# A change to a kernel

A Trainium2 kernel in raw Bass. Each change is traced through the code before it is run; then its result is given, and at the end why.

## The inputs

From the reference program:

~~~python
D_MODEL = 1024
BATCH = 1
SEQ = 512
DEPTH = 2
N_MIXERS = 2
N_LAYERS_A = (DEPTH + 1) // 2
N_LAYERS_B = DEPTH // 2
FOX_HEADS = 16
FOX_HEAD_DIM = D_MODEL // FOX_HEADS
Q_BLOCK = 128
FOX_IN = 4 * D_MODEL + FOX_HEADS
RET_HEADS = 4
RET_QK_DIM = D_MODEL // RET_HEADS
RET_V_DIM = 2 * D_MODEL // RET_HEADS
RET_CHUNK = 128
RET_IN = 2 * RET_HEADS * RET_QK_DIM + 2 * RET_HEADS * RET_V_DIM
N_GROUPS = 4
EXPERTS_PER_GROUP = 8
N_EXPERTS = N_GROUPS * EXPERTS_PER_GROUP
TOP_K = 2
EXPERT_FF = D_MODEL // 2
MOE_BLOCK = 128
EPS = 1e-6
NEG_INF = -1e30
ROPE_BASE = 10000.0
F32 = jnp.float32
GRID_W = 64
CTX_LEN = 256
ROPE_THETA = 10000.0
NORM_EPS = 1e-6
HEAD_DIM = 64
A_HEADS = 8
A_KV_HEADS = 2
A_WINDOW = 128
A_BLOCK = 128
B_HEADS = 8
B_Q_LORA = 384
B_KV_LORA = 256
B_NOPE = 64
B_ROPE = 32
B_V = 64
B_BLOCK = 128
C_HEADS = 16
C_KH = 8
C_KW = 16
A_WIDTH = A_HEADS * HEAD_DIM
A_KV_WIDTH = A_KV_HEADS * HEAD_DIM
B_WIDTH = B_HEADS * B_V
AB_MIX = A_WIDTH + B_WIDTH
def setup_inputs(seed=0):
    out = dict(first_inputs(seed))
    for name, value in second_inputs(seed + 1).items():
        if name != "x":
            out[name + "_2"] = value
    return out
def setup_inputs(seed=0):
    import zlib
    import numpy as np
    out = dict(_drawn_inputs(seed))
    spreads = {}
    factors = {'ret_gn_gain': 5.112,
     'norm_mix': 3.351,
     'router_group_b': 4.847,
     'router_expert_b': 5.041,
     'norm_final': 2.852,
     'ctx_2': 2.843,
     'ada_b_2': 7.329,
     'norm_g_2': 8.0,
     'a_sink_2': 8.0,
     'b_q_norm_g_2': 8.0,
     'b_w_uq_2': 4.763,
     'b_kv_norm_g_2': 8.0,
     'c_rpb_2': 7.887}
    for name, (base, spread) in spreads.items():
        noise = np.random.default_rng([zlib.crc32(name.encode()), seed]).standard_normal(out[name].shape)
        drawn = base * np.exp(spread * noise) if base else spread * noise
        out[name] = __import__('jax').numpy.asarray(drawn.astype(out[name].dtype))
    for name, factor in factors.items():
        out[name] = (out[name] * factor).astype(out[name].dtype)
    return out
~~~

## The kernel

This version passes the check below. Parts that the changes do not touch are left out, as marked.

~~~python
from contextlib import ExitStack
import numpy as np
import concourse.bass as bass
from concourse import mybir
F32 = mybir.dt.float32
U32 = mybir.dt.uint32
ALU = mybir.AluOpType
ACT = mybir.ActivationFunctionType
AXX = mybir.AxisListType.X
P = 128
D = 1024
KC = D // P
SEQ, CTX = 512, 256
NT, NCT = SEQ // P, CTX // P
NTA = NT + NCT
BANK = 512
EPS = 1e-6
NEG = -1e30
FOX_H, DH = 16, 64
# ... lines 20 to 34 left out
LATE = 2
C_ID, C_CAUSAL, C_ANTI, C_ONES, C_BEFORE = 0, 128, 256, 384, 512
# ... lines 37 to 66 left out
        for at, fn in ((at_cos, np.cos), (at_sin, np.sin)):
# ... lines 68 to 80 left out
    for at, name in ((V_MIX, "norm_mix"), (V_FFN, "norm_ffn"), (V_NG, "norm_g_2"), (V_C, "c_2"), (V_CC, "c_ctx_2"),
                     (V_GN, "ret_gn_gain"), (V_BQ, "b_q_norm_g_2"), (V_BKV, "b_kv_norm_g_2"), (V_END, "ada_b_2")):
# ... lines 83 to 90 left out
    at = GRID - 1 - n // 2
    wide[:, :, at:at + n] = rpb
    return np.stack([wide[:, :, GRID - 1 - q:2 * GRID - 1 - q] for q in range(GRID)], 1)
def build(nc, io):
    ctx = ExitStack()
    with ctx:
        def sb(name, shape, dt=F32):
            return ctx.enter_context(nc.sbuf_tensor(name, shape, dt))
# ... lines 99 to 103 left out
        def dram(name, shape):
            return nc.dram_tensor(name, shape, F32, kind="Internal").ap()
        H = sb("H", [P, NT, D])
        HC = sb("HC", [P, NCT, D])
        XT = sb("XT", [P, KC, NTA * P])
# ... lines 109 to 111 left out
        modc = sb("modc", [P, 2, 24, 2])
# ... lines 113 to 130 left out
        psum = ctx.enter_context(nc.psum_tensor("psum", [P, 8 * BANK], F32))
# ... lines 132 to 134 left out
        ident = cst[:, C_ID:C_ID + P]
        ones = cst[:, C_ONES:C_ONES + P]
        def bank(i, n=BANK, p=P):
            return psum[0:p, i * BANK:i * BANK + n]
        def region(at, *shape):
            n = int(np.prod(shape))
            assert at + n <= arena_f, (at, shape)
            v = arena[:, at:at + n]
            names = "abcd"[:len(shape)]
            if len(shape) == 1:
                return v
            return v.rearrange(f"p ({' '.join(names)}) -> p {' '.join(names)}",
                               **{m: s for m, s in zip(names, shape)})
        class Count:
            def __init__(self, name):
                self.sem, self.n = sem(name), 0
            def on(self, ins):
                self.n += 1
                ins.then_inc(self.sem, 1)
# ... lines 154 to 163 left out
            def add(cls, *pieces):
                u = len(cls.units)
                cls.units.append(pieces)
                cls.per[u % RING] += 16 * len(pieces)
                cls.value.append(cls.per[u % RING])
                return u
# ... lines 170 to 176 left out
            def load(cls, sp, u):
                if u >= RING:
                    sp.wait_ge(*cls.freed[u - RING])
                for at, k, n, src in cls.units[u]:
                    sp.dma_start(cls.view(u, at, k, n), src.rearrange("(k p) n -> p k n", p=P))\
                        .then_inc(w_ready[u % RING], 16)
# ... lines 183 to 192 left out
            def inline(self):
                timeline.remove(self)
                return self
            def s(self, name):
                return sem(f"{self.kind or self.tag}_{name}")
            def at(self, name):
                return sum(x.totals().get(name, 0) for x in self.earlier)
            def till(self, name, k):
                return self.s(name), self.at(name) + k
            def pe(self, pe): pass
# ... lines 203 to 205 left out
            def sp(self, sp): pass
        class Start(Stage):
            ZERO = rt[:, 0:8, :].rearrange("p a b -> p (a b)")
            def act(self, act):
                act.dma_start(cols[:, 0:V_END], io["vectors"][:, 0:V_END]).then_inc(self.s("vec"), 16)
                act.dma_start(adab[:, :], io["vectors"][:, V_END:V_END + 48]).then_inc(self.s("vec"), 16)
                act.dma_start(sinkb[:, :], io["vectors"][:, V_END + 48:V_END + 56]).then_inc(self.s("vec"), 16)
# ... lines 213 to 222 left out
            def sp(self, sp):
                for t in range(NT):
                    sp.dma_start(H[:, t, :], io["x"][0, t * P:(t + 1) * P, :]).then_inc(self.s(f"rows{t}"), 16)
                    if t == 0:
                        sp.dma_start(cst[:, :], io["consts"]).then_inc(self.s("const"), 16)
        def clear_blocks(sp):
            sp.dma_start(HC[:, :, :], io["ctx_2"][0].rearrange("(t p) d -> p t d", p=P)).then_inc(sem("start_context"), 16)
# ... lines 230 to 305 left out
            def pe(self, pe):
                pe.wait_ge(self.s("rows_a"), self.at("rows_a") + self.totals()["rows_a"])
                if self.side > 1:
                    pe.wait_ge(self.s("rows_v"), self.at("rows_v") + self.totals()["rows_v"])
                for c in range(self.chunks):
                    for t in range(self.tiles):
                        i = pe.transpose(bank(c % 8)[:, t * P:(t + 1) * P], self.scaled[:, t, c * P:(c + 1) * P], ident)
                    i.then_inc(self.s("turned"), 1)
        QUARTERS = (0, 0), (0, 1), (1, 0), (1, 1)
        class RawNorm(Stage):
# ... lines 316 to 333 left out
            def pe(self, pe):
                for g in range(2):
                    self.rows_there(pe, g)
                    for c in range(KC):
                        for t in range(2):
                            i = pe.transpose(bank(4 * g + c // 2)[:, c % 2 * 2 * P + t * P:c % 2 * 2 * P + (t + 1) * P],
                                             self.row(2 * g + t)[:, c * P:(c + 1) * P], ident)
                        if c % 2:
                            i.then_inc(self.s("turned"), 1)
                for g in range(2):
                    pe.wait_ge(self.s("rstd"), self.at("rstd") + g + 1)
                    pe.wait_ge(self.s("rows_a"), self.at("rows_a") + 3 + g)
                    pe.matmul(bank(2 + g, 2 * P), ones, self.DIAG[:, g, :], start=True, stop=True).then_inc(self.s("spread"), 1)
# ... lines 347 to 365 left out
            def diagonals(self, dve, r):
                for g in range(2):
                    dve.tensor_tensor(self.DIAG[:, g, :].rearrange("p (t n) -> p t n", t=2), ident.unsqueeze(1).broadcast_to([P, 2, P]),
                                      r[:, 2 * g:2 * g + 2].unsqueeze(2).broadcast_to([P, 2, P]), ALU.mult).then_inc(self.s("rstd"), 1)
# ... lines 370 to 416 left out
        class Products(Stage):
# ... lines 418 to 422 left out
            gate = None
# ... lines 424 to 431 left out
            def job(self, eng, fill, take, units=(), release=(), n_banks=1, after=(), scratch=False, onto=None, needs=()):
# ... lines 433 to 438 left out
                else:
                    bs = [self.on[(self.banks + i) % self.width] for i in range(n_banks)]
                    self.banks += n_banks
                j = dict(eng=eng, fill=fill, take=take, units=units, banks=bs, release=release,
                         k=self.count[eng], scratch=scratch, index=self.fills, needs=needs, filled=(),
                         after=[*after, *(self.holder[b] for b in bs if b in self.holder)])
                for b in bs:
                    self.holder[b] = j
                self.jobs.append(j)
                return j
            def side(self, eng, take, units=(), filled=(), needs=()):
                self.count[eng] += 1
                j = dict(eng=eng, fill=None, take=take, units=units, banks=(), k=self.count[eng], scratch=False,
                         needs=needs, filled=filled, after=())
                self.jobs.append(j)
                return j
            def taken(self, eng, j):
                eng.wait_ge(self.s("taken_" + j["eng"]), self.at("taken_" + j["eng"]) + j["k"])
            def pe(self, pe, first=0, last=None):
                for j in self.jobs[first:last]:
                    if not j["fill"]:
                        continue
                    for a in j["after"]:
                        self.taken(pe, a)
                    for u in j["units"]:
                        self.weights.wait(pe, u)
                    i = j["fill"](pe, [bank(b) for b in j["banks"]])
                    i.then_inc(self.s("filled"), 1)
            def all_taken(self, eng):
                for who in "va":
                    eng.wait_ge(self.s("taken_" + who), self.at("taken_" + who) + self.count[who])
            def drains(self, eng, who, first=0, last=None):
                for j in self.jobs[first:last]:
                    if j["eng"] == who:
                        if j["fill"]:
                            eng.wait_ge(self.s("filled"), self.at("filled") + j["index"])
                        else:
                            for u in j["units"]:
                                self.weights.wait(eng, u)
                        for f in j["filled"]:
                            eng.wait_ge(self.s("filled"), self.at("filled") + f["index"])
                        for n in j["needs"]:
                            self.taken(eng, n)
                        if j["scratch"] and j["k"] > 1:
                            eng.wait_ge(self.s("taken_" + who), self.at("taken_" + who) + j["k"] - 1)
                        j["take"](eng, [bank(b) for b in j["banks"]]).then_inc(self.s("taken_" + who), 1)
            def pool_sums(self, pool):
                if self.count["p"]:
                    self.drains(pool, "p")
                    pool.wait_ge(self.s("taken_p"), self.at("taken_p") + self.count["p"])
            def dve(self, dve):
                self.drains(dve, "v")
            def act(self, act):
                self.drains(act, "a")
            def pool(self, pool):
                self.drains(pool, "p")
        def mm_T(u, at, k, n, cols_, x, tok, ntok, weights=Weights):
            def fill(pe, ps):
                w = weights.view(u, at, k, n)
                for c in range(k):
                    i = pe.matmul(ps[0][0:cols_[1] - cols_[0], 0:ntok], w[:, c, cols_[0]:cols_[1]],
                                  x[:, c, tok:tok + ntok], start=(c == 0), stop=(c == k - 1))
                return i
            return fill
        def mm_R(u, at, k, n, c0, width, x, t, weights=Weights):
            def fill(pe, ps):
                w = weights.view(u, at, k, n)
                for c in range(k):
                    i = pe.matmul(ps[0][:, 0:width], x[:, c, t * P:(t + 1) * P], w[:, c, c0:c0 + width],
                                  start=(c == 0), stop=(c == k - 1))
                return i
            return fill
        def turn(srcs):
            def fill(pe, ps):
                for n, s in enumerate(srcs):
                    w = s.shape[-1]
                    i = pe.transpose(ps[0][0:w, n * P:(n + 1) * P], s, ident)
                return i
            return fill
        def copy_out(side, dst, scale=None):
            def take(eng, ps):
# ... lines 520 to 528 left out
        def act_out(dst, func):
            def take(eng, ps):
# ... lines 531 to 545 left out
        class Sevens:
# ... lines 547 to 550 left out
            def quarter(self, h, s):
# ... lines 552 to 555 left out
            def token_sum(self, n):
# ... lines 557 to 559 left out
                needs = {2: (1,), 4: (2,)}.get(n, ())
# ... lines 561 to 565 left out
            def weight_sums(self, u, tokens=False, eng="v"):
# ... lines 567 to 573 left out
                self.t2 = self.p.side(eng, lambda dve, ps: dve.tensor_tensor(self.T2, w(1, 1), self.T1, ALU.subtract), units=(u,),
                                      filled=[self.last["p6"]] if "p6" in self.last else [],
                                      needs=[self.t1, *([self.last["t4"]] if "t4" in self.last else [])])
# ... lines 577 to 580 left out
            def fill(self, A, B, tokens_first, onto=False):
                def fill(pe, ps):
                    for i in range(2):
                        for c in range(4):
                            x, w = (A[:, c, i * P:(i + 1) * P], B[:, c, :]) if tokens_first else (B[:, c, i * P:(i + 1) * P], A[:, c, :])
                            m = pe.matmul(ps[0][:, 2 * P * i:2 * P * (i + 1)], x, w, start=(not onto and i == 0 and c == 0), stop=(c == 3),
                                          skip_group_check=True)
                    return m
                return fill
            def unit(self, u, tokens_first, out=None, scale=None, func=None, then=None, lead=False, hook=None, post=None, early=None, when=None):
# ... lines 591 to 605 left out
                def taker(s, m, plus):
                    if hook:
                        return lambda dve, ps: hook(dve, s, m, view(ps), plus)
                    def take(dve, ps):
# ... lines 610 to 631 left out
                gate = p.gate if lead else None
                def gated_fill(n, fill):
                    def gated(pe, ps):
                        pe.wait_ge(*gate[n])
# ... lines 636 to 642 left out
                p6 = p.job("v", self.fill(S[1], self.T2, tokens_first), lambda dve, ps: added(self.U2, view(ps), self.P1)(dve),
                           after=[self.t2, *([self.sums[2]] if 2 in self.sums else [])], needs=[p1, *was("c12", "c21")])
                if not lead:
                    p2 = second()
                t4 = p.side("v", lambda dve, ps: dve.tensor_tensor(w(1, 0), w(1, 0), self.T2, ALU.subtract), filled=[p2], needs=[self.t2])
                p7 = p.job("v", self.fill(S[2], w(0, 1), tokens_first), lambda dve, ps: added(self.U3, view(ps), self.U2)(dve),
                           after=[self.t3, *([self.sums[3]] if 3 in self.sums else [])], needs=[p6, *was("c22")])
# ... lines 650 to 657 left out
                c12 = p.job("v", self.fill(S[3], w(1, 1), tokens_first, True), taker(0, 1, self.U2), onto=p5, units=(u,), release=(1,),
                            after=[self.sums[4]] if 4 in self.sums else [], needs=[p6], scratch=bool(hook))
# ... lines 660 to 665 left out
        class OutProj(Stage):
# ... lines 667 to 680 left out
            def jobs(self):
# ... lines 682 to 686 left out
            def pe(self, pe):
                Weights.wait(pe, self.u)
# ... lines 689 to 700 left out
            def spread(self, pe, g):
                pe.wait_ge(self.s("diag"), self.at("diag") + g + 1)
                if g:
                    pe.wait_ge(self.s("gate"), self.at("gate") + g)
# ... lines 705 to 709 left out
            def dve(self, dve):
                for g in self.gates():
                    if g:
                        dve.wait_ge(self.s("gate"), self.at("gate") + g)
# ... lines 714 to 716 left out
                for n, (t, half) in enumerate(self.jobs()):
# ... lines 718 to 723 left out
                    if half == 0 and t in (0, NT):
                        dve.wait_ge(self.s("gate"), self.at("gate") + 1 + t // NT)
# ... lines 726 to 729 left out
            def pool(self, pool):
                if self.layer is None:
                    return
                for n, (t, half) in enumerate(self.jobs()):
                    dst = self.row(t)[:, half * BANK:(half + 1) * BANK]
                    pool.wait_ge(self.s("added"), self.at("added") + n + 1)
                    pool.tensor_tensor(dst, self.tmp[:, n % 2, :], dst, ALU.add).then_inc(self.s("summed"), 1)
            def act(self, act):
                for g in self.gates():
                    act.wait_ge(self.s("spread"), self.at("spread") + g + 1)
                    act.activation(self.gate[:, g, :], psum[:, 6 * BANK:8 * BANK], ACT.Copy).then_inc(self.s("gate"), 1)
        class Attend(Stage):
            kind = "attend"
# ... lines 743 to 748 stand in the diff
                self.P = region(0, 4, 768)
                self.PT = region(3072, 2, 2, 6, P)
                self.parts, self.unit, self.first, self.pairs = [], [], [0], []
                self.more(heads, nq, window, scores, keys, v, out)
            def more(self, heads, nq, window, scores, keys, v, out):
                self.parts.append((window, scores, keys, v, out, nq))
                k = len(self.parts) - 1
                for pair in range(heads // 2):
                    self.pairs.append((k, pair, len(self.unit)))
                    for r in range(2 * nq):
                        self.unit.append((k, 2 * pair + r % 2, r // 2))
# ... lines 760 to 778 left out
            def steps(self):
                return range(self.units + self.LAG + 3)
# ... lines 781 to 783 left out
            def pe(self, pe):
                for n in self.steps():
                    if n < self.units:
                        if n >= self.depth:
                            pe.wait_ge(self.s("exp"), self.at("exp") + n - self.depth + 1)
                        k, h, i = self.unit[n]
                        masks = self.add(i) if self.add and self.masks_on_pe else []
                        for c0, c1, lhsT, rhs in self.parts[k][1](h, i):
                            here = [a for a in masks if c0 <= a[0] < c1]
                            ins = pe.matmul(self.s_at(n, c0, c1), lhsT, rhs, start=True, stop=True)
                            for m0, m1, mask in here:
                                ins = pe.matmul(self.s_at(n, m0, m1), ident, mask, start=False, stop=True,
                                                skip_group_check=True)
                        ins.then_inc(self.s("scored"), 1)
                    u = n - self.LAG
                    if 0 <= u < self.units:
# ... lines 800 to 805 stand in the diff
                    earlier = [g[0] for w in (u - 1, u - 2) if w >= 0 for g in self.groups(w) if g[1] == b]
                    if earlier:
                        pe.wait_ge(self.s("pt"), self.at("pt") + earlier[0] + 1)
                    for j in range(k):
                        i = pe.transpose(bank(b)[:, j * P:(j + 1) * P], self.P[:, u % 4, (k0 + j) * P:(k0 + j + 1) * P], ident)
                    i.then_inc(self.s("turned"), 1)
            def weigh(self, pe, m):
# ... lines 813 to 823 stand in the diff
                for n in self.steps():
                    u = n - self.LAG
                    if 0 <= u < self.units:
                        m = u // 2
                        if m >= 2:
                            act.wait_ge(self.s("weighed"), self.at("weighed") + m - 1)
                        for item, b, k0, k in self.groups(u):
                            act.wait_ge(self.s("turned"), self.at("turned") + item + 1)
                            act.activation(self.PT[:, m % 2, u % 2, k0:k0 + k, :],
                                           bank(b)[:, 0:k * P].rearrange("p (k q) -> p k q", k=k), ACT.Copy)\
                                .then_inc(self.s("pt"), 1)
                    if n < self.units:
                        h = self.unit[n][1]
                        self.before_exp(act, n)
                        act.wait_ge(self.s("max"), self.at("max") + n + 1)
                        if n >= 4:
                            act.wait_ge(self.s("turned"), self.at("turned") + self.first[n - 3])
                        lo, hi = self.window(n)
                        if self.sink:
# ... lines 843 to 848 stand in the diff
                k, h, i = self.unit[n]
                adds = self.add(i) if self.add and not self.masks_on_pe and k == 0 else []
                for c0, c1, a in adds:
                    ins = dve.tensor_tensor(self.s_at(n, c0, c1), self.s_at(n, c0, c1), a, ALU.add)
                if adds:
                    dve_step.then(dve, ins)
                ins = dve.tensor_reduce(sm[:, 0, n:n + 1], self.s_at(n, *self.window(n)), AXX, ALU.max, negate=True)
                if self.sink:
                    dve_step.then(dve, ins)
                    ins = dve.tensor_tensor(sm[:, 0, n:n + 1], sm[:, 0, n:n + 1], self.nsink[:, h:h + 1], ALU.min)
                return ins
            def dve(self, dve):
                ends = {(self.pairs + [(0, 0, self.units)])[p + 1][2]: p for p in range(len(self.pairs))}
                for n in self.steps():
# ... lines 863 to 866 left out
                        self.normalise(dve, n - 1)
                    u = n - self.LAG - 1
                    if u in ends:
                        p = ends[u]
# ... lines 871 to 877 stand in the diff
                rs = sm[:, 1, n:n + 1]
                if self.sink:
                    dve_step.then(dve, dve.tensor_tensor(rs, rs, sm[:, 3, n:n + 1], ALU.add))
                dve_step.then(dve, dve.reciprocal(sm[:, 2, n:n + 1], rs))
                p = self.P[:, n % 4, 0:hi - lo]
                dve.tensor_scalar(p, p, sm[:, 2, n:n + 1], None, ALU.mult).then_inc(self.s("norm"), 1)
        class Sinks(Attend):
            def maximum(self, dve, n):
                k, h, i = self.unit[n]
# ... lines 887 to 899 left out
        def seven_proj(tag, halves, w, layer):
            p = Products(tag)
            us = [Weights.add((0, KC, BANK, w[:, BANK * b:BANK * (b + 1)])) for b in range(2)]
            use_units(p, *us)
            GATE, DIAG, TMP = region(0, D), region(1024, KC, P), region(2048, 4, 2, 256)
            sevens = Sevens([region(12288 + 1024 * a, 4, 256) for a in range(4)], region(4096, 4, 256), region(5120, 4, 256), halves).begin(p)
            def diagonals(dve, ps):
                for c in range(KC):
                    i = dve.tensor_scalar(DIAG[:, c, :], ident, modc[:, layer, 16 + c, 0:1], None, ALU.mult)
                return i
            laid = p.side("v", diagonals)
            gate = []
            def spread_gate():
                for half in range(2):
                    def fill(pe, ps, half=half):
                        for c in range(4):
                            i = pe.matmul(ps[0][:, c * P:(c + 1) * P], ones, DIAG[:, half * 4 + c, :], start=(c == 0), stop=(c == 3),
                                          skip_group_check=True)
                        return i
# ... lines 919 to 922 left out
            for b in range(2):
                def gated(dve, s, m, sums, plus, b=b):
# ... lines 925 to 929 left out
                    if plus is not None:
                        dve_step.then(dve, dve.tensor_tensor(tmp, sums, plus, ALU.add))
                        sums = tmp
# ... lines 933 to 938 left out
                def add(s, m, made, b=b):
                    if b and s != m:
                        return
                    dst = place_of(b, s, m)
                    added[b, s, m] = p.side("p", lambda pool, ps: pool.tensor_tensor(dst, TMP[:, 2 * s + m], dst, ALU.add), needs=[made])
# ... lines 944 to 947 left out
        class LastProj(OutProj):
            Y, G, JUNK = region(4096, NT, D), region(8192, D), region(9216, D)
            def act(self, act):
                act.dma_start(self.G, io["final_g_2"].partition_broadcast(P)).then_inc(sem("last_gain"), 16)
                super().act(act)
                for t in range(NT):
# ... lines 954 to 956 left out
                    act.activation(self.JUNK, H[:, t, :], ACT.Square, accum_out=st[:, 0, t:t + 1]).then_inc(sem("last_squared"), 1)
            def sp(self, sp):
                Weights.load(sp, self.unit)
                for t in range(NT):
                    sp.wait_ge(sem("last_made"), t + 1)
                    sp.dma_start(io["out"][0, t * P:(t + 1) * P, :], self.Y[:, t, :]).then_inc(sem("last_stored"), 16)
                sp.wait_ge(sem("last_stored"), 16 * NT)
            def made(self, dve, t):
# ... lines 965 to 968 left out
                dve.scalar_tensor_tensor(self.Y[:, t, :], H[:, t, :], r, self.G, ALU.mult, ALU.mult).then_inc(sem("last_made"), 1)
# ... lines 970 to 986 left out
        class RouteProj(OutProj):
# ... lines 988 to 1041 left out
            def pe(self, pe):
                if self.ready:
                    pe.wait_ge(*self.ready)
                Weights.wait(pe, self.u)
# ... lines 1046 to 1086 left out
            def act(self, act):
# ... lines 1088 to 1097 left out
                def scale(g):
                    act.wait_ge(*self.n("rstd", g + 1))
                    act.wait_ge(*self.n("squared", 2 * g + 2))
                    for t in range(2 * g, 2 * g + 2):
                        act.activation(self.rows[:, t, :], H[:, t, :], ACT.Copy, scale=st[:, 3, t:t + 1]).then_inc(self.r("rowed"), 1)
# ... lines 1103 to 1121 left out
            A = rt[:, 2:4, :].rearrange("p k (t e) -> p k t e", t=NT)
# ... lines 1123 to 1214 left out
                def add(n):
                    t, half = self.jobs()[n]
                    dst = H[:, t, half * BANK:(half + 1) * BANK]
                    dve.wait_ge(self.s("filled"), self.at("filled") + n + 1)
                    dve.tensor_tensor(dst, bank(self.bank0 + n % 4), dst, ALU.add).then_inc(self.s("added"), 1)
# ... lines 1220 to 1320 left out
            def add(cls, *pieces):
                u = len(cls.units)
                cls.units.append(pieces)
                cls.per[u % 2] += 16 * len(pieces)
                cls.value.append(cls.per[u % 2])
                return u
# ... lines 1327 to 1333 left out
            def load(cls, pool, u):
                if u >= 2:
                    pool.wait_ge(*cls.freed[u - 2])
                for at, k, n, src in cls.units[u]:
                    pool.dma_start(cls.view(u, at, k, n), src.rearrange("(k p) n -> p k n", p=P)).then_inc(cls.loaded[u % 2], 16)
# ... lines 1339 to 1356 left out
        class ContextLane(Stage):
# ... lines 1358 to 1377 left out
            def norm_act(self, act, rows, junk):
                act_step.then(act, act.activation(junk, HC[:, 0, :], ACT.Square, accum_out=s2[:, 0, 0:1]))
                act.activation(junk, HC[:, 1, :], ACT.Square, accum_out=s2[:, 0, 1:2]).then_inc(self.norm.s("squares"), 1)
                act.wait_ge(*self.norm.till("rstd", 1))
                act.activation(rows[:, 0, :], HC[:, 0, :], ACT.Copy, scale=s2[:, 3, 0:1]).then_inc(self.norm.s("rows_a"), 1)
# ... lines 1383 to 1416 left out
        class ContextMixing(ContextLane):
            W0 = ContextLane.W0
            ZT, QA = region(W0, KC, CTX), region(W0 + 2048, 4, CTX)
            KA, VA = region(W0 + 3072, CTX), region(W0 + 3328, NCT, P)
            CQT, CKVT, VB = region(W0 + 3584, 3, CTX), region(W0 + 4352, 2, CTX), region(W0 + 4864, NCT, 256)
            PX, PTX = region(W0 + 5376, 2, NCT, CTX), region(W0 + 6400, 2, NCT, CTX)
            KR = region(W0 + 7424, CTX)
            CQ, CKV = (region(W0 + 7680, Q_LORA), region(W0 + 4352, Q_LORA)), region(W0 + 4864, NCT, KV_LORA)
            ROWS, JUNK = region(W0 + 2048, NCT, D), region(W0 + 4096, D)
# ... lines 1426 to 1429 left out
            def jobs(self):
                w = io["ab_in_w_2"][0]
                X, CW = self.XC, ContextWeights
# ... lines 1433 to 1552 left out
            def steps(self, e, part):
                if 11 <= e < 21:
                    return [(e - 11, 0, 8)] if part else []
                if 24 <= e < 27:
                    return [(8 + 2 * (e - 24) + part, 8, 12)]
                if 28 <= e < 31:
                    return [(12 + 2 * (e - 28) + part, 12, 16)]
                return []
# ... lines 1561 to 1719 left out
        class ContextValues(ContextLane):
            W0 = ContextLane.W0
            ZT, GATE, DIAG = region(W0, KC, CTX), region(W0 + 2048, D), region(W0 + 3072, KC, P)
            TMP, ROWS, JUNK = region(W0 + 4096, 2, 256), region(W0 + 4608, NCT, D), region(W0 + 6656, D)
# ... lines 1724 to 1758 left out
            def pe(self, pe, e, part):
                if not part:
                    return
                if e == 5:
                    pe.wait_ge(self.s("fetched"), 16)
                self.out.pe(pe, *in_share(e, 5, 13, 10))
                if e == 14:
                    self.out.all_taken(pe)
                    self.norm_pe(pe, self.ROWS)
                if e == 15:
                    self.normed(pe)
                self.last.pe(pe, *in_share(e, 15, 27, 16))
# ... lines 1771 to 1842 left out
            def s(self, name):
                return sem(f"{self.tag if name[:2] == 'x_' else self.kind}_{name}")
# ... lines 1845 to 2139 left out
        class CombineNorm(RawNorm):
            JUNK = region(3 * NT * D, D)
# ... lines 2142 to 2164 left out
        class CombineNorms(RawNorm):
            Z = region(2 * NT * D, NT, D)
            G, JUNK = HC[:, 0, :], region(13312, D)
# ... lines 2168 to 2217 left out
            def sp(self, sp):
                for u in self.us:
                    Weights.load(sp, u)
                if not self.half:
                    clear_blocks(sp)
# ... lines 2223 to 2257 left out
        def use_units(stage, *us):
            def sp(eng):
                for u in us:
                    Weights.load(eng, u)
            stage.sp = sp
# ... lines 2263 to 2290 left out
            def fill(pe, ps):
                w = Weights.view(unit, 0, KC, 512)
                for c in range(KC):
                    for g in range(4):
                        i = pe.matmul(ps[0][32 * g:32 * g + 32, 0:P], cmod[:, c, :], w[:, c, g * P:(g + 1) * P],
                                      start=(c == 0), stop=(c == KC - 1))
                return i
# ... lines 2298 to 2308 left out
        def fox():
            QT, KT = region(12288, 8, SEQ), region(16384, 8, SEQ)
            V, GT = region(20480, NT, 512), region(22528, 4, SEQ)
# ... lines 2312 to 2316 left out
            def small(pool):
                pool.dma_start(wr[:, :, 0:FOX_H], w[:, 4 * D:4 * D + FOX_H].rearrange("(c p) g -> p c g", p=P)).then_inc(sem("forget_w"), 16)
                pool.dma_start(bf[0:FOX_H], io["fox_b_f"][0].unsqueeze(1)).then_inc(sem("forget_w"), 16)
# ... lines 2320 to 2323 left out
            for g in range(2):
# ... lines 2325 to 2334 left out
                def forget(p=p):
                    def fill(pe, ps):
                        pe.wait_ge(*p.gate[3])
                        for k in range(KC):
                            i = pe.matmul(ps[0][0:FOX_H, :], wr[:, k, 0:FOX_H], XT[:, k, 0:SEQ], start=(k == 0), stop=(k == KC - 1))
                        return i
# ... lines 2341 to 2364 left out
        def place(tag):
            return next(k for k, stage in enumerate(timeline) if stage.tag == tag)
# ... lines 2367 to 2379 left out
        R_SUM, R_COS, R_SIN = (region(15360 + 512 * a, 2, 256) for a in range(3))
        R_BN, R_MV = region(24000, NT, 6), region(24064, NT, 2)
        class Retain(Stage):
# ... lines 2383 to 2388 left out
            def sp(self, sp):
                self.inner.sp(sp)
# ... lines 2391 to 2409 left out
            def dve(self, dve):
# ... lines 2411 to 2414 left out
                self.inner.drains(dve, "v", 0, self.lead)
# ... lines 2416 to 2425 left out
                self.inner.drains(dve, "v", self.lead, self.first)
                for c in range(0, 4, 2):
                    i = self.take(dve, c)
                i.then_inc(self.s("laid"), 1)
                self.inner.drains(dve, "v", self.first)
# ... lines 2431 to 2442 left out
            def act(self, act):
                roots(self, act, NT)
                self.inner.drains(act, "a", 0, self.first)
                for c in range(1, 4, 2):
                    i = self.take(act, c)
                i.then_inc(self.s("laid"), 1)
                self.inner.drains(act, "a", self.first)
# ... lines 2450 to 2532 left out
        def tok_T(p, us, at, k, n, cs, x, dst, take_of, eng, ctx_too=True, release=False):
# ... lines 2534 to 2538 left out
        ZT_A, ZT_B = region(9216, 4, SEQ), region(24000, 4, SEQ)
        def mixer_a():
            QT, KT = region(12288, 8, SEQ), region(18432, 2, SEQ)
            V, ZT = region(19968, NTA, P), ZT_A
            QR, KR, TMP = region(0, NT, 512), region(2048, NT, P), region(2560, 4, 256)
            QSUM = region(17408, 2, 256)
# ... lines 2545 to 2623 left out
        class LoraNorms(Stage):
# ... lines 2625 to 2635 left out
            def act(self, act):
                for i, (k, t) in enumerate(self.items):
# ... lines 2638 to 2641 left out
                    if t == NT - 1:
                        ins = act.nop()
                        ins.then_inc(self.s("squares"), 1)
# ... lines 2645 to 2649 left out
            JUNK = region(8704, 512)
# ... lines 2651 to 2666 left out
            def pe(self, pe):
                self.p.all_taken(pe)
                for i, (k, c) in enumerate(self.places()):
                    pe.wait_ge(self.s("scaled"), NT * (k + 1))
                    src, dst, gain = self.target(i)
                    rows = self.sides[k][0]
                    for t in range(NT):
                        ins = pe.transpose(src[:, t * P:(t + 1) * P], rows[:, t, c * P:(c + 1) * P], ident)
                    ins.then_inc(self.s("turned"), 1)
        class LoraProducts(Products):
            norms, latents, rest = None, None, 0
            def pe(self, pe):
                super().pe(pe)
                self.norms.pe(pe)
            def act(self, act):
                self.drains(act, "a", 0, self.rest)
                self.norms.act(act)
                self.drains(act, "a", self.rest)
                self.norms.out_act(act)
            def dve(self, dve):
                self.drains(dve, "v", 0, self.rest)
                self.norms.dve(dve)
                self.drains(dve, "v", self.rest)
                self.norms.out_dve(dve)
        def mixer_b():
            cqT, ckvT, KR = region(12288, 3, NTA * P), region(14592, 2, NTA * P), region(16128, NTA, B_ROPE)
            QT, KT = region(16320, 4, NTA * P), region(19392, 4, NTA * P)
            V = region(22464, NTA, 256)
            CQ, CKV = region(4608, NTA, Q_LORA), region(6912, NTA, KV_LORA)
            TMP = region(8448, 4, 64)
# ... lines 2697 to 2705 left out
            for t in range(NT):
                s = "va"[t % 2]
                latents[0].append(p.job(s, mm_R(u1, 0, KC, 384, 0, 384, XT, t), copy_out(s, CQ[:, t, :]), units=(u1,),
                                        release=(1,) if t == NT - 1 else ()))
# ... lines 2710 to 2712 left out
            for t in range(NT):
                def take(dve, ps, t=t):
# ... lines 2715 to 2720 left out
                latents[1].append(p.job("v", mm_R(u2, 0, KC, 288, 0, 288, XT, t), take, units=(u2,),
                                        release=(1,) if t == NT - 1 else (), scratch=True))
# ... lines 2723 to 2725 left out
            QR, KRW = region(0, 2, 4, B_QK), region(768, 2, 4, B_QK)
            TQ = region(1536, 4, 64)
            scale = B_QK ** -0.5
            for g in range(2):
# ... lines 2730 to 2739 left out
                for t in range(NT):
# ... lines 2741 to 2754 left out
                    for which, fill, take, buf, dst, sc in (
                            (0, mm_R(uq, 0, 3, 384, 0, 384, cqT, t), takeq, QR, QT, scale),
                            (1, mm_R(uq, 1152, 2, 512, 0, 512, ckvT, t), takek, KRW, KT, None)):
                        made = p.job("v", fill, take, units=(uq,), release=(1,) if which and t == NT - 1 else (),
                                     after=[turned[which][t % 2]] if turned[which][t % 2] else [], scratch=True)
                        def later(t=t, buf=buf, dst=dst, sc=sc, made=made):
                            def take(eng, ps):
# ... lines 2762 to 2773 left out
        class Neighbours(Attend):
            table = 1
            TT = region(22528, 2, 2, 14, GRID)
            def load(self, pool, h):
                for j0, p0 in ((1, 0), (0, GRID)):
                    pool.dma_start(self.TT[p0:p0 + GRID, h // 2 % 2, h % 2], io["bands"][self.h0 + h, :, j0:j0 + 14, :])\
                        .then_inc(self.s(f"bias{h // 2 % 2}"), 16)
            def maximum(self, dve, n):
                seg, h, i = self.unit[n]
# ... lines 2783 to 2785 left out
                at = (6 - 2 * i) * GRID
                m, x = sm[:, 0, n:n + 1], self.s_at(n, P, P + SEQ)
                dve_step.then(dve, dve.tensor_reduce(m, self.s_at(n, P + SEQ, P + SEQ + CTX), AXX, ALU.max))
# ... lines 2789 to 2799 stand in the diff
                    pool.wait_ge(self.s(s), self.at(s) + 64 * (h // 4 + 1))
                    pool.tensor_tensor(x, x, cst[:, C_WIN:C_WIN + GRID].unsqueeze(1).broadcast_to([P, 14, GRID]), ALU.add)\
                        .then_inc(self.s("banded"), 1)
        class BandProducts(FetchingProducts):
            neighbours = None
            def pool(self, pool):
                for h in range(4):
                    self.neighbours.load(pool, h)
                super().pool(pool)
                self.neighbours.band(pool, range(4))
        def mixer_c():
            w = io["c_in_w_2"][0]
# ... lines 2812 to 2818 stand in the diff
                us = [Weights.add((0, KC, 512, w[:, D * i + 512 * g:D * i + 512 * (g + 1)])) for i in range(4)]
                use_units(p, *us)
                if g:
                    p.slack = {(e, "pool"): 1 for e in ("pe", "act", "dve")}
                rows = lambda hh: slice(hh * DH, (hh + 1) * DH)
                def queries(s, m, QT=QT):
                    return [(QT[half, hh, 2 * m:2 * m + 2, 256 * s:256 * (s + 1)], lambda x, hh=hh: x[rows(hh)])
                            for hh in range(2) for half in (slice(0, DH), slice(DH, P))]
# ... lines 2827 to 2838 left out
                sevens.begin(p).weight_sums(us[0], tokens=(g == 0), eng="v")
                sevens.unit(us[0], False, queries, scale=DH ** -0.5, then=lambda: sevens.weight_sums(us[1]), lead=True)
                sevens.unit(us[1], False, latent_keys, then=lambda: sevens.weight_sums(us[2]))
                sevens.unit(us[2], True, whole(V[:, 0:NT]), then=lambda: sevens.weight_sums(us[3]))
                sevens.unit(us[3], False, turned_whole(ZT), func=ACT.Silu)
                def scores(h, i, QT=QT, KT=KT):
                    q = QT[:, h % 2, h // 2, i * P:(i + 1) * P]
                    return [(P, 4 * P, q[0:DH], KT[0:DH, h, :]), (4 * P, 7 * P, q[DH:P], KT[DH:P, h, :])]
                a = Neighbours(f"na{g}", 8, NT, lambda i: (P, P + 768), scores,
                               lambda i: range(NTA), lambda h, kt, V=V: V[:, kt, h * DH:(h + 1) * DH],
# ... lines 2849 to 2859 stand in the diff
        for part in parts:
            part()
        block = ctx.enter_context(nc.Block())
# ... lines 2863 to 2889 left out
def kernel(**inputs):
# ... lines 2891 to 2896 left out
    io = {k[3:]: nc.dram_tensor(k, a.shape, mybir.dt.from_np(a.dtype), kind="ExternalInput").ap() for k, a in arrays.items()}
    io["out"] = nc.dram_tensor("out", (1, SEQ, D), F32, kind="ExternalOutput").ap()
# ... lines 2899 to 2901 left out
~~~

## The check

Each version is built for the chip and then run in the instruction-level simulator with its race detector on. The run must end, and the outputs must be finite and agree with the reference within bounds. A version can fail by a data race, a semaphore race, a deadlock, NaN or inf, wrong values, a read of memory that it has not written, or a refusal by the build. The simulator fills memory that was never written with NaN and refuses most reads of bytes that still belong to an earlier tile.

## Change 1, to the kernel above

~~~diff
--- before.py
+++ after.py
@@ -743,6 +743,16 @@
             LAG = 3
             table = 0
             nsink = rt[:, 11, 0:8]
+            OUT = 6, 7
+            inner = None
+            def share(self, n):
+                k, m = len(self.inner.jobs), len(self.steps())
+                return k * max(n, 0) // m, k * (max(n, -1) + 1) // m
+            def sp(self, sp):
+                if self.inner:
+                    self.inner.sp(sp)
+            def out_at(self, pair):
+                return self.OUT[pair % len(self.OUT)] * BANK
             def __init__(self, tag, heads, nq, window, scores, keys, v, out, add=None, sink=False, masks_on_pe=False):
                 super().__init__(tag)
                 self.heads, self.add, self.sink, self.masks_on_pe = heads, add, sink, masks_on_pe
@@ -800,6 +810,8 @@
                         self.turn(pe, u)
                     if u >= 2 and u % 2 == 0 and u <= self.units:
                         self.weigh(pe, u // 2 - 1)
+                    if self.inner:
+                        self.inner.pe(pe, *self.share(n))
             def turn(self, pe, u):
                 pe.wait_ge(self.s("norm"), self.at("norm") + u + 1)
                 for item, b, k0, k in self.groups(u):
@@ -813,11 +825,12 @@
                 k, h, i = self.unit[2 * m]
                 keys, pair, v = self.keys(2 * m), self.pair_of(2 * m), self.parts[k][3]
                 pe.wait_ge(self.s("pt"), self.at("pt") + self.first[2 * m + 2])
-                if i == 0 and pair >= 2:
-                    pe.wait_ge(self.s("out"), self.at("out") + pair - 1)
+                if i == 0 and pair >= len(self.OUT):
+                    pe.wait_ge(self.s("out"), self.at("out") + pair + 1 - len(self.OUT))
+                at = self.out_at(pair) + i * P
                 for n, kt in enumerate(keys):
                     for hh in range(2):
-                        ins = pe.matmul(psum[hh * DH:(hh + 1) * DH, (6 + pair % 2) * BANK + i * P:(6 + pair % 2) * BANK + (i + 1) * P],
+                        ins = pe.matmul(psum[hh * DH:(hh + 1) * DH, at:at + P],
                                         v(h + hh, kt), self.PT[:, m % 2, hh, n, :], start=(n == 0), stop=(n == len(keys) - 1))
                 ins.then_inc(self.s("weighed"), 1)
             def act(self, act):
@@ -843,6 +856,10 @@
                             act.activation(sm[:, 3, n:n + 1], sinkb[:, h:h + 1], ACT.Exp, bias=sm[:, 0, n:n + 1])
                         act.activation(self.P[:, n % 4, 0:hi - lo], self.s_at(n, lo, hi), ACT.Exp,
                                        bias=sm[:, 0, n:n + 1], accum_out=sm[:, 1, n:n + 1]).then_inc(self.s("exp"), 1)
+                    if self.inner and n:
+                        self.inner.drains(act, "a", *self.share(n - 1))
+                if self.inner:
+                    self.inner.drains(act, "a", self.share(n)[0])
             def before_exp(self, act, n):
                 pass
             def maximum(self, dve, n):
@@ -871,7 +888,12 @@
                         k, pair, at = self.pairs[p]
                         out, nq = self.parts[k][4](pair), self.parts[k][5]
                         dve.wait_ge(self.s("weighed"), self.at("weighed") + u // 2)
-                        dve.tensor_tensor(out, bank(6 + p % 2)[:, 0:nq * P], out, ALU.mult).then_inc(self.s("out"), 1)
+                        o = psum[:, self.out_at(p):self.out_at(p) + nq * P]
+                        dve.tensor_tensor(out, o, out, ALU.mult).then_inc(self.s("out"), 1)
+                    if self.inner and n:
+                        self.inner.drains(dve, "v", *self.share(n - 1))
+                if self.inner:
+                    self.inner.drains(dve, "v", self.share(n)[0])
             def normalise(self, dve, n):
                 lo, hi = self.window(n)
                 dve.wait_ge(self.s("exp"), self.at("exp") + n + 1)
@@ -2789,11 +2811,18 @@
                 dve_step.then(dve, dve.tensor_tensor_reduce(x, x, tt[:, at:at + SEQ], 1.0, m, ALU.add, ALU.max, m))
                 return dve.tensor_scalar(m, m, -1.0, None, ALU.mult)
             def pool(self, pool):
-                for pair in range(1, self.heads // 2 - 1):
-                    pool.wait_ge(self.s("max"), self.at("max") + 2 * NT * pair)
-                    for h in range(2 * pair + 2, 2 * pair + 4):
-                        self.load(pool, h)
-                    self.band(pool, range(2 * pair + 2, 2 * pair + 4))
+                for n in self.steps():
+                    pair = n // (2 * NT)
+                    if n % (2 * NT) == 0 and 1 <= pair < self.heads // 2 - 1:
+                        pool.wait_ge(self.s("max"), self.at("max") + 2 * NT * pair)
+                        for h in range(2 * pair + 2, 2 * pair + 4):
+                            self.load(pool, h)
+                    if n % (2 * NT) == 2 and 1 <= pair < self.heads // 2 - 1:
+                        self.band(pool, range(2 * pair + 2, 2 * pair + 4))
+                    if self.inner and n:
+                        self.inner.drains(pool, "p", *self.share(n - 1))
+                if self.inner:
+                    self.inner.drains(pool, "p", self.share(n)[0])
             def band(self, pool, heads):
                 for h in heads:
                     x, s = self.TT[:, h // 2 % 2, h % 2], f"bias{h // 2 % 2}"
@@ -2812,7 +2841,8 @@
             sevens = Sevens([region(18432 + 1024 * a, 4, 256) for a in range(4)], region(0, 4, 256), region(1024, 4, 256))
             for g in range(2):
                 QT, KT = region(6144, 2, 4, SEQ), region(10240, 8, NTA // 2 * P)
-                V, ZT = region(13312, NTA, 512), region(16384, 4, SEQ)
+                V = region(13312, NTA, 512)
+                ZT = region(16384, 4, SEQ) if g else HC[:, :, :].rearrange("p (r a) n -> p r (a n)", r=1).rearrange("p r (c n) -> p (r c) n", c=4)
                 p = BandProducts(f"pc{g}")
                 p.pairs = [(KT[DH:P, hh::2, P:3 * P], context_k_c[hh * DH:(hh + 1) * DH, 4 * g:4 * (g + 1), :]) for hh in range(2)]
                 p.pairs.append((V[:, NT:NTA, :], context_v_c[:, :, 512 * g:512 * (g + 1)]))
@@ -2849,11 +2879,37 @@
                                lambda r, ZT=ZT: ZT[:, r, :])
                 a.h0 = 8 * g
                 p.neighbours = a
-                u = Weights.add((0, 4, D, io["c_out_w_2"][0][512 * g:512 * (g + 1), :]))
-                if g:
-                    LastProj(f"oc{g}", u, 4, ZT, NT, 1).unit = u
-                else:
-                    use_units(OutProj(f"oc{g}", u, 4, ZT, NT, 1), u)
+                if not g:
+                    first_gate = ZT
+                    continue
+                us = [Weights.add((0, 4, D, io["c_out_w_2"][0][512 * k:512 * (k + 1), :])) for k in range(2)]
+                a.OUT = 6,
+                GATE, DIAG, TMP = region(18432, D), region(19456, KC, P), region(20480, 4, 256)
+                x = a.inner = Products("oc0", width=1, on=(7,)).inline()
+                def diagonals(dve, ps):
+                    for c in range(KC):
+                        i = dve.tensor_scalar(DIAG[:, c, :], ident, modc[:, 1, 16 + c, 0:1], None, ALU.mult)
+                    return i
+                laid = x.side("v", diagonals)
+                gate = []
+                for quarter in range(4):
+                    def fill(pe, ps, quarter=quarter):
+                        for c in range(2):
+                            i = pe.matmul(ps[0][:, c * P:(c + 1) * P], ones, DIAG[:, quarter * 2 + c, :], start=(c == 0), stop=(c == 1),
+                                          skip_group_check=True)
+                        return i
+                    gate.append(x.job("a", fill, lambda act, ps, quarter=quarter: act.activation(GATE[:, 256 * quarter:256 * (quarter + 1)], ps[0][:, 0:256], ACT.Copy),
+                                      after=[laid]))
+                sums = []
+                for n in range(4 * NT):
+                    t, at = n // 4, slice(256 * (n % 4), 256 * (n % 4 + 1))
+                    made = x.job("v", mm_R(us[0], 0, 4, D, at.start, 256, first_gate, t),
+                                 lambda dve, ps, n=n, at=at: dve.tensor_tensor(TMP[:, n % 4, :], ps[0][:, 0:256], GATE[:, at], ALU.mult),
+                                 units=(us[0],), release=(1,) if n == 4 * NT - 1 else (), needs=[gate[n % 4], *sums[max(0, n - 4):max(0, n - 3)]])
+                    sums.append(x.side("p", lambda pool, ps, t=t, n=n, at=at: pool.tensor_tensor(H[:, t, at], TMP[:, n % 4, :], H[:, t, at], ALU.add),
+                                       needs=[made]))
+                use_units(x, us[0])
+                LastProj("oc1", us[1], 4, ZT, NT, 1).unit = us[1]
         parts = [lambda: Start("start"), fox, lambda: moe(0, free_in_fox), retention, lambda: moe(1, free_in_retention),
                  mixer_a, mixer_b,
                  lambda: mod_norms(1), mixer_c]
~~~

### Trace

1. The hunks.
- `Attend` gains `OUT`, `inner`, `share`, `sp`, `out_at`.
- `pe`, `act`, `dve` run a share of the inner jobs each step.
- `weigh` and the `out` product take their bank from `out_at`; the `out` wait uses `len(self.OUT)`.
- `Neighbours.pool` loops over steps: `load` at `n % 8 == 0`, `band` at `n % 8 == 2`, inner "p" jobs.
- `ZT` for g = 0 becomes a view of `HC`.
- `oc0` becomes an inner `Products` of `na1` on bank 7; `na1` keeps bank 6; regions `GATE`, `DIAG`, `TMP`; both weight units are added at g = 1.

2. Shares. `na1` has 8 heads and nq = 4: 4 pairs, 32 units, 32 + 3 + 3 = 38 steps. Inner jobs: `laid` is 0, gates 1 to 4, `made` n is 5 + 2n, sum n is 6 + 2n, so 37 jobs. `share(n)` is `37n//38` to `37(n+1)//38`: share(0) is empty, share(1) is [0,1), share(2) is [1,2), share(37) is [36,37). PE handles job j at step j + 1, the drains at step j + 2. The tail call `drains(..., self.share(n)[0])` with n = 37 covers job 36, the last pool sum, so every job is drained once.

3. Can the waits close a cycle? Gate 0 (job 1) is filled at PE step 2 after `laid`, which DVE issues at the end of its step 2. DVE up to step 2 needs scores 0 to 2, which PE issues at the head of its steps before the inner call. Job 2 at PE step 3 waits for ACT's take of job 1 at the end of ACT step 3. ACT step 3 waits on `turned` of unit 0 (PE step 3, before the inner call) and `max` 4 (DVE step 3, from scores of PE step 3). All of these precede the blocked point. Jobs 3 and 4 repeat this one step later; job 5 at PE step 6 waits for ACT step 6 likewise. From job 7 on, the bank holder is two jobs back: PE step 8 waits for DVE step 7. `made` n needs `sums[n-4]`, job 2n − 2, drained at pool step 2n, against DVE step 2n + 7. Every edge points to the same or an earlier step.

4. Pool. At n = 8 it waits for `max` 8 (DVE step 7), loads heads 4 and 5, then drains job 6, which needs `made` 0 from DVE step 7. `band` runs at n = 10; before it pool drains job 8, needing DVE step 9. Heads 4 and 5 start at unit 16, so the `banded` wait in `maximum` (left out) falls at DVE step 16. Pair 2: load at n = 16, band at 18, use at unit 24. The `max` wait that frees the `TT` slot is kept in front of the loads, and `band` keeps its wait of `64 * (h // 4 + 1)`.

5. One output bank. Pair p starts with `weigh(m = 4p)` at u = 8p + 2, waiting on `out` ≥ at + p + 1 − 1 = p. DVE makes the product for pair p − 1 at u = 8p, its step 8p + 4, after `weighed` ≥ 4p, issued by PE at step 8p + 3. PE waits at step 8p + 5. So the read of bank 6 ends before the rewrite. With `OUT = 6, 7` the formula gives `pair - 1`, the old value. Within a pair each i opens with `start=True` on its own columns after the previous group has ended; the Trainium skill, PSUM — Partial Sum Buffer, says this clears bits and leaves data, so finished columns survive.

6. Bank 7. `s_at` and `groups` are left out; the old `weigh` owned 6 and 7, so they use lower banks. Each inner fill waits on `self.holder[b]`, the previous take. DVE and ACT never read bank 7 together: `made` 0 is filled only after gate 3 is taken. In the gate fill, c = 0 clears the bank's bits, and c = 1 overwrites columns 128 to 255 where the bits are clear.

7. Arena. `GATE` is 18432 to 19456, `DIAG` to 20480, `TMP` to 21504. That lies inside the Sevens sums (18432 to 22528), below `TT` at 22528 and above `ZT` (16384 to 18432), `V`, `KT`, `QT`, `P`, `PT`. The sums are read by `pc1` only, and both groups add their token sums within their own stage or keep them until then. `weight_sums(tokens=(g == 0))` builds them at g = 0 and g = 1 reuses them; the overwrite comes in `na1`, after the last use. Formerly `oc0` ran between the two groups; now nothing does. The order between `pc1` and `na1` rests on the stage barrier, lines left out.

8. `HC` as gate. `HC` is [128, 2, 1024], 2048 floats; the first rearrange gives [128, 1, 2048], valid since t steps 1024, and the second [128, 4, 512], the shape of `ZT`. It is written by `turned_whole(ZT)` in `pc0`, scaled in place in `na0`, and read in `na1` by `mm_R`. `pc0` fetches context keys and values from `context_k_c` and `context_v_c`, not from `HC`. Does `mod_norms(1)` or `pc1` still read `HC`? Those lines are left out; `mod_norms(1)` precedes `pc0`, and no printed line of `pc1` names `HC`.

9. A new adjacency: `na0` is now followed by `pc1`, which has `p.slack = {(e, "pool"): 1 ...}`. That slack was written for `oc0`'s pool sums. With it, PE, ACT and DVE of `pc1` may start before pool finishes `na0`. Pool's last work there is the `band` of heads 6 and 7, which DVE consumes in `na0` before it ends, and it touches only `TT`. In the other direction pool in `pc1` loads `TT` heads 0 to 3, while `na0`'s DVE reads `TT` to its end; the slack keys loosen only waits on pool, so pool's own barrier stands as printed.

10. `TMP` and `H`. Slot n % 4 is rewritten only after sum n − 4 is taken; slices give `[0:0]` for n < 4, `[0:1]` for n = 4, `[11:12]` for n = 15. Sums write disjoint column quarters of `H`. All pool operands are SBUF; the DVE product has one PSUM input. `LastProj` updates `H` in the next stage; the final pool sum is ordered by the barrier (left out).

11. Weights. Units run: four for `pc0`, four for `pc1`, `us[0]`, `us[1]`. `Attend.sp` loads `us[0]` through `inner.sp`, set by `use_units`; its ring slot is freed by a `pc1` unit or earlier. `us[0]` is released on job n = 15, and `LastProj.sp` loads `us[1]`. Other `Attend` stages have `inner` None and an empty `sp`. `mm_R` reads columns `at.start` to +256 of a 1024-wide view over 4 chunks, matching rows 0 to 511.

12. Counts. `.inline()` is existing code that removes the stage from the timeline; how `earlier` counts `filled` and `taken_*` for it is left out. No `Products` stage is created after `oc0`. `LastProj` and `OutProj` counts come from `totals`, which drop the removed stage on their own.

13. Weighing. No printed line gives a cycle, an unordered access or a wrong index. The riskiest new access is the rewrite of bank 6 by each pair, closed by `pe.wait_ge(self.s("out"), self.at("out") + pair + 1 - len(self.OUT))`. Remaining doubt sits in unseen barrier and slack lines and in late users of `HC`, which would show as a data race or as wrong values. The forecast is a pass.

Verdict before the run: it passes the check (chance of passing: 70 in 100).

### Result

The version passed the check. It also gave the right result on a Trainium2 chip.

## Why change 1 passed

A near version failed with a data race:

~~~text
PsumBankConflict: PSUM bank conflict (core 0): Activation READ(psum) and the earlier PE WRITE(psum) both use PSUM bank 7, partitions 0-31, and nothing orders them: the earlier instruction is PE instruction #7624 and engine Activation is only synchronized with PE instructions through #7622.
Prior Instruction I-12917 :  PE Matmult out=[dt.float32@psum_set+3968:[[4096, 128], [1, 128]]] in=[dt.float32@arena_set+19840:[[26624, 128], [1, 128]], dt.float32@cst_set+384:[[1240, 128], [1, 128]]] start_tensor_calc=False stop_tensor_calc=True tile_size=(128, 128) tile_position=(0, 0)  update:S[products_filled]++1
[cut]
~~~

From that version to this one (the hunks that bear on the fault; 5 others are left out):

~~~diff
--- before.py
+++ after.py
@@ -495,7 +493,4 @@
             def pool(self, pool):
                 self.drains(pool, "p")
-        class HalfBankProducts(Products):
-            def place(self, b):
-                return psum[:, 256 * b:256 * (b + 1)]
         def mm_T(u, at, k, n, cols_, x, tok, ntok, weights=Weights):
             def fill(pe, ps):
@@ -2891,5 +2886,5 @@
                 a.OUT = 6,
                 GATE, DIAG, TMP = region(18432, D), region(19456, KC, P), region(20480, 4, 256)
-                x = a.inner = HalfBankProducts("oc0", width=2, on=(14, 15)).inline()
+                x = a.inner = Products("oc0", width=1, on=(7,)).inline()
                 def diagonals(dve, ps):
                     for c in range(KC):
~~~

The moved projection shares PSUM bank 7 among PE, ACT and DVE, and `Products("oc0", width=1, on=(7,))` keeps that safe. `job` adds `self.holder[b]` to `after`, and `pe` calls `self.taken(pe, a)` before filling. With one key, 7, every fill waits until the previous take has completed.

The near version used `HalfBankProducts("oc0", width=2, on=(14, 15))`, whose `place` returns `psum[:, 256 * b:256 * (b + 1)]`: columns 3584 to 3840 and 3840 to 4096, both halves of bank 7 (7 × 512 = 3584). The keys 14 and 15 differ, so a fill waits only for the take two fills back.

The message's matmul writes `psum_set+3968` (3840 + 128) from `arena_set+19840` (19456 + 3 × 128): `DIAG[:, 3, :]`, so quarter 1, c = 1. ACT is synchronized only through #7622, two instructions before #7624, so just before quarter 1's two matmuls. In the printed step order that is the last transpose of unit 0, which ACT awaits through `turned` in step 3, and ACT's drain at the end of that step is quarter 0's copy into `GATE`.

The rule comes from the Trainium skill, PSUM — Partial Sum Buffer: two engines on one bank and quadrant collide even on disjoint columns, so the guard must be per bank and quadrant (per bank is the simple version), not per column. The message agrees. No chip run of the near version is shown; this version was right on the chip.

The trace in hindsight. Step 6 decided it: each fill waits on the holder of bank 7. Step 3's `max` 4 at DVE step 3 and step 4's `max` 8 at DVE step 7 agree with each other (unit n's maximum at step n), though the lines are left out. Step 4's "before it pool drains job 8" is false: job 8 is drained at pool step 10, after `band`, which comes first in that step; the order does no harm. "From job 7 on, the bank holder is two jobs back" holds. Step 7's "formerly `oc0` ran between the two groups; now nothing does" holds, since `na0` belongs to group 0; its "The sums are read by `pc1` only" is a slip, since `pc0` uses the same `sevens`. Steps 6 to 10 and 12 rested on left-out lines; the simulator pass settles the doubts on barriers, slack and `HC` for the check.

To carry over. When matmul jobs and their PSUM evacuations are interleaved into another stage with few banks left, check that the key which orders a fill after the previous take names a whole bank; two half-bank slots tracked separately leave PE and the reader unordered in one bank.
